# A change to a kernel

A Trainium2 kernel in Tile for eight cores. Each change is traced through the code before it is run; then its result is given, and at the end why.

## The inputs

From the reference program:

~~~python
D_MODEL = 1024
BATCH = 1
SEQ = 1024
DEPTH = 2
D_CONV = 512
CONV_WIDTH = 31
N_HEADS = 8
D_HEAD_OUT = 64
D_ATTN = N_HEADS * D_HEAD_OUT
D_MIX = D_CONV + D_ATTN
Q_LORA = 256
KV_LORA = 128
N_IDX_HEADS = 8
D_IDX = 64
TOPK_MAX = 256
N_BUCKETS = 32
MAX_DISTANCE = 128
Q_BLOCK = 128
EPS = 1e-6
SPLIT_SIZES = (D_CONV, D_CONV, D_CONV, Q_LORA, KV_LORA, D_IDX, N_IDX_HEADS, D_ATTN)
D_IN_PROJ = sum(SPLIT_SIZES)
kernel_name = "hymba_conformer_dsa_hybrid"
_drawn_inputs = setup_float32
def setup_float32(seed: int = 0) -> dict:
    key = jax.random.key(0)
    ks = jax.random.split(key, 24)
    f32 = jnp.float32
    nrm = lambda k, shape, s: jax.random.normal(k, shape, f32) * s
    return {
        "x": nrm(ks[0], (BATCH, SEQ, D_MODEL), 1.0),
        "c": nrm(ks[1], (BATCH, D_MODEL), 1.0),
        "w_ada": nrm(ks[2], (DEPTH, D_MODEL, 3 * D_MODEL), D_MODEL ** -0.5),
        "b_ada": nrm(ks[3], (DEPTH, 3 * D_MODEL), 0.02),
        "g_pre": 1.0 + nrm(ks[4], (DEPTH, D_MODEL), 0.05),
        "w_in": nrm(ks[5], (DEPTH, D_MODEL, D_IN_PROJ), D_MODEL ** -0.5),
        "conv_w": nrm(ks[6], (DEPTH, CONV_WIDTH, D_CONV), CONV_WIDTH ** -0.5),
        "conv_b": nrm(ks[7], (DEPTH, D_CONV), 0.02),
        "conv_ln_g": 1.0 + nrm(ks[8], (DEPTH, D_CONV), 0.05),
        "conv_ln_b": nrm(ks[9], (DEPTH, D_CONV), 0.02),
        "w_pw2": nrm(ks[10], (DEPTH, D_CONV, D_CONV), D_CONV ** -0.5),
        "q_norm_g": 1.0 + nrm(ks[11], (DEPTH, Q_LORA), 0.05),
        "w_uq": nrm(ks[12], (DEPTH, Q_LORA, N_HEADS * KV_LORA), Q_LORA ** -0.5),
        "w_qidx": nrm(ks[13], (DEPTH, Q_LORA, N_IDX_HEADS * D_IDX), Q_LORA ** -0.5),
        "kv_norm_g": 1.0 + nrm(ks[14], (DEPTH, KV_LORA), 0.05),
        "w_uv": nrm(ks[15], (DEPTH, N_HEADS, KV_LORA, D_HEAD_OUT), KV_LORA ** -0.5),
        "rel_bias": nrm(ks[16], (N_BUCKETS, N_HEADS), 0.5),
        "w_out": nrm(ks[17], (DEPTH, D_MIX, D_MODEL), D_MIX ** -0.5),
        "g_post": 1.0 + nrm(ks[18], (DEPTH, D_MODEL), 0.05),
    }
def setup_float32(seed=0):
    import zlib
    import numpy as np
    out = dict(_drawn_inputs(seed))
    spreads = {}
    factors = {'conv_b': 3.65, 'conv_ln_b': 4.943, 'q_norm_g': 4.189}
    for name, (base, spread) in spreads.items():
        noise = np.random.default_rng([zlib.crc32(name.encode()), seed]).standard_normal(out[name].shape)
        drawn = base * np.exp(spread * noise) if base else spread * noise
        out[name] = __import__('jax').numpy.asarray(drawn.astype(out[name].dtype))
    for name, factor in factors.items():
        out[name] = (out[name] * factor).astype(out[name].dtype)
    return out
def setup_inputs():
    return {k: jnp.asarray(v).astype(jnp.bfloat16) for k, v in setup_float32(0).items()}
~~~

## The kernel

This version passes the check below. Parts that the changes do not touch are left out, as marked.

~~~python
import contextlib
import math
import numpy as np
import ml_dtypes
from concourse import mybir
import concourse.bass as bass
from concourse.libnrt import PhysicalAddress, get_dma_mask_from_physical, logical_to_physical_core_id
F32 = mybir.dt.float32
BF = mybir.dt.bfloat16
HF = mybir.dt.float16
I32 = mybir.dt.int32
A = mybir.AluOpType
ACT = mybir.ActivationFunctionType
AX = mybir.AxisListType
GROUPS = [list(range(8))]
NB = 9
BIG = 1e30
SAFE = 80.0
NEAR = 128 + 369
def input_shard_spec():
    r8 = ("core_a", "core_b", "hbm")
    return {
        "w_ada": (None, None, r8),
        "b_ada": (None, r8),
        "conv_w": (None, None, r8),
        "conv_b": (None, r8),
    }
def _buckets(n):
    nf = np.maximum(n, 1).astype(np.float32)
    large = 16 + (np.log(nf / np.float32(16)) / np.float32(math.log(8.0)) * np.float32(16)).astype(np.int32)
    large = np.minimum(large, 31)
    return np.where(n < 16, n, large)
# ... lines 33 to 55 left out
    ident = np.eye(128, dtype=np.float32)
    return (causal.reshape(8, 128, 1024).astype(bf), onehot.astype(bf), coef, ident)
def kernel(tc, ins, outs):
    nc = tc.nc
    V, S, G, P, SP = nc.vector, nc.scalar, nc.gpsimd, nc.tensor, nc.sync
# ... lines 61 to 66 left out
    with es:
# ... lines 68 to 71 left out
        psB = es.enter_context(tc.psum_pool(name="psB", bufs=2))
        psM = es.enter_context(tc.psum_pool(name="psM", bufs=2))
        uid = [0]
        def nm(s):
            uid[0] += 1
            return f"{s}{uid[0]}"
        def ct(shape, dt, name):
            return con.tile(shape, dt, name=nm(name))
        def wt(shape, dt, tag, bufs=1):
            return wk.tile(shape, dt, name=nm(tag), tag=tag, bufs=bufs)
        def big(dt=F32):
            return psB.tile([128, 1024] if dt == F32 else [128, 2048], dt, name=nm("big"), tag="big")
        def half():
            return psB.tile([128, 512], F32, name=nm("half"), tag="big")
        def hold():
            return [psS.tile([128, 512], F32, name=nm("hold"), tag=f"hold{i}") for i in range(2)]
        def sm(dt=F32):
            return psM.tile([128, 512] if dt == F32 else [128, 1024], dt, name=nm("sm"), tag="sm")
        def flat(t):
            return t[:].rearrange("p a b -> p (a b)")
        def gather(dst, src, pat, a2a=False):
            with tc.collective(replica_groups=GROUPS, shared_outs=[dst[:]], sems=1) as cc:
                (recv,) = cc.sems
                kw = dict(rearrange=pat) if a2a else dict(repeat=pat)
                inc = cc.remote_dma_broadcast_einops(dst[:], src[:], remote_sem=recv, **kw)
                cc.wait_inc(recv, inc, acquire=[dst[:]])
        W = [{}, {}]
        WSEG = dict(cr=(1536, 1992), ua=(0, 512), ub=(512, 1024), gc=(1024, 1536), ga=(1992, 2504))
        def wcol(l, k, c0, n):
            for key, (a, b) in WSEG.items():
                if a <= c0 and c0 + n <= b:
                    return W[l][key][:, k, c0 - a:c0 - a + n]
            raise AssertionError
        def wtile(l, key, shape):
            if key in W[l]:
                return W[l][key]
            W[l][key] = wk.tile(shape, BF, name=nm(key), tag="w_" + key, bufs=1)
            return W[l][key]
# ... lines 110 to 132 left out
        SHP = dict(ada=[128, 8, 384], wqi=[128, 2, 512], wuq=[128, 2, 1024], wpw=[128, 8, 512], wuv=[128, 8, 64], wout=[128, 8, 1024])
        SHP.update({key: [128, 8, b - a] for key, (a, b) in WSEG.items()})
        def gate(l, keys, ev, eng=None):
            eng = eng or G
            for key in keys:
                t = wtile(l, key, SHP[key])
                if key in ("wpw", "wout"):
                    eng.tensor_copy(t[:, :, 0:1], ev.unsqueeze(1).to_broadcast([128, 8, 1]))
                else:
                    eng.tensor_copy(t[0:1, 0:1, 0:1], ev[0:1].unsqueeze(1))
                load(l, key)
# ... lines 144 to 147 left out
        x_row = ct([128, 1024], BF, "xrow")
        S.dma_start(out=vecA[0:8, :], in_=ins["c"].rearrange("l (j p) -> (l j) p", p=128))
        load(0, "ada")
        S.dma_start(out=identf[:], in_=d_ident[:, :])
        S.dma_start(out=vecA[8:14, :], in_=ins["b_ada"].rearrange("l (j p) -> (l j) p", p=128))
# ... lines 153 to 180 left out
        c40 = ct([128, 1], F32, "c40")
        V.memset(c40[:], 40.0)
        def const(shape, dt, name, val):
            t = ct(shape, dt, name)
            V.memset(t[:], val)
            return t
        onesH = const([128, 128], HF, "onesH", 1.0)
# ... lines 188 to 200 left out
        def warm(n, src, t=None):
            t = sm() if t is None else t
            for _ in range(n):
                P.matmul(t[:], lhsT=zt[:, 0:128], rhs=src, start=True, stop=True)
        warm(3, zt[:])
        ident = ct([128, 128], BF, "ident")
# ... lines 207 to 223 left out
        MOD = []
        def adaln_mm(l):
            pm = adaln_p(l)
            return adaln_g(l, pm)
        def adaln_p(l):
            pm = sm()
            for j in range(3):
                for k in range(8):
                    P.matmul(pm[:, j:j + 1], lhsT=W[l]["ada"][:, k, 128 * j:128 * j + 128], rhs=cact[:, k:k + 1], start=(k == 0), stop=(k == 7))
            return pm
        def adaln_g(l, pm):
            mine = ct([128, 3], F32, "mmine")
            V.tensor_tensor(mine[:], pm[:, 0:3], vA[:, 8 + 3 * l:11 + 3 * l], op=A.add)
            allm = ct([128, 8, 3], F32, "mall")
            gather(allm, mine, "R p f -> S p R f")
            return allm, mine
        def adaln_post(l, allm):
            m = allm[:].rearrange("p r j -> p (r j)")
            Ac = ct([128, 8], F32, "Ac")
            V.scalar_tensor_tensor(Ac[:], m[:, 8:16], 1.0, vB[:, 8 * l:8 * l + 8], op0=A.add, op1=A.mult)
            Gp = ct([128, 8], F32, "Gp")
            V.tensor_tensor(Gp[:], m[:, 16:24], vB[:, 16 + 8 * l:24 + 8 * l], op=A.mult)
            MOD.append((Ac, m[:, 0:8], Gp))
        T = ct([128, 8, 32], HF, "T")
        nrb = ct([33, 8], BF, "nrb")
        V.tensor_scalar(nrb[:], rb[:], -1.0, None, op0=A.mult)
        def bias_table():
            pb = half()
            P.matmul(pb[:, 0:256].rearrange("p (m h) -> p m h", h=8), lhsT=oh[:, 0:128], rhs=nrb[:].unsqueeze(1).to_broadcast([33, 32, 8]), start=True, stop=False)
            for m in range(32):
                u0 = 369 - 16 * (m // 2) - m % 2
                P.matmul(pb[:, 8 * m:8 * m + 8], lhsT=oh[:, u0:u0 + 128], rhs=rb[:], start=False, stop=(m == 31))
            S.activation(T[:], pb[:, 0:256].rearrange("p (m h) -> p h m", h=8), ACT.Copy)
# ... lines 257 to 276 left out
        XN = [pxn[k // 4][:, 128 * (k % 4):128 * (k % 4) + 128] if k < 7 else pxn[2][:, 0:128] for k in range(8)]
        for k in range(8):
            for i in range(2):
                P.matmul(XN[k], lhsT=x_row[:, 128 * k:128 * k + 128], rhs=dx[:, i, :], start=(i == 0), stop=(i == 1))
        xT = ct([128, 8, 128], F32, "xT")
        cw = ct([128, 96], F32, "cw")
        E = ct([128, 2, 32], F32, "E")
        V.memset(E[:], 0.0)
        II = ct([128, 64], BF, "II")
        V.tensor_tensor(II[:], ident[:, 0:64], ident[:, 64:128], op=A.add)
        def conv_vectors_t(pcw):
            for h in range(2):
                P.transpose(pcw[64 * h:64 * h + 64], convr[:], ident[0:96, 0:96])
        def conv_vectors():
            for l in range(2):
                V.tensor_copy(E[0:64, l, 1:32], cw[0:64, 31 * l:31 * l + 31])
                V.tensor_copy(E[64:128, l, 0:31], cw[64:128, 31 * l:31 * l + 31])
                V.tensor_scalar(LB[l][:], cw[:, 80 + 8 * l:88 + 8 * l], 40.0, None, op0=A.add)
        LB = [ct([128, 8], F32, "lnb") for _ in range(2)]
        DG = [ct([128, 16, 128], BF, "dg") for _ in range(2)]
        def conv_taps(eng, l, k0, k1):
            for k in range(k0, k1):
                for b in range(2):
                    eng.tensor_scalar(DG[l][:, k, 64 * b:64 * b + 64], II[:], E[:, l, 31 - b - 2 * k:32 - b - 2 * k], None, op0=A.mult)
        nthr = ct([128, 2], F32, "nthr")
        gr = ct([1, 40], F32, "gr")
        gk = ct([1, 2], F32, "gk")
        gmax = gmax0
        def safety_a(pgm):
            P.transpose(pgm[0:1, 320:360], gmax[:], identf[0:40, 0:40])
        def safety_b():
            bm = ct([1, 1], F32, "bm")
            V.tensor_tensor(bm[:], gr[:, 38:39], gr[:, 39:40], op=A.max)
            V.tensor_scalar(bm[:], bm[:], -2.0, SAFE, op0=A.mult, op1=A.add)
            V.tensor_scalar(bm[:], bm[:], 1e-3, None, op0=A.max)
            V.tensor_scalar(gk[:], gr[:, 36:38], 1e-6, None, op0=A.max)
            V.reciprocal(gk[:], gk[:])
            V.tensor_scalar(gk[:], gk[:], bm[:], None, op0=A.mult)
            V.tensor_tensor(gk[:], gk[:], gk[:], op=A.mult)
        def safety_c():
            pg2 = sm()
            P.matmul(pg2[:, 0:2], lhsT=onef[:], rhs=gk[:], start=True, stop=True)
            S.activation(nthr[:], pg2[:, 0:2], ACT.Copy)
        def sigmoid_tail(dst, e):
            S.activation(e, e, ACT.Ln, bias=1.0)
            S.activation(dst, e, ACT.Exp, scale=-1.0)
        for l in range(2):
            w = W[l]
            hT = wt([128, 8, 128], HF, "hT")
            wqd = wt([128, 2, 8, 128], BF, "wqd")
            def dup_wqi():
                for b in range(2):
                    V.tensor_copy(wqd[:, :, :, 64 * b:64 * b + 64], w["wqi"][:].rearrange("p k (h d) -> p k h d", h=8))
            if l == 0:
                adaln_post(0, allm0)
                src, onact = XN, (4, 5, 6)
            else:
                dup_wqi()
                rst = wt([128, 128], F32, "rst", 2)
                sq = wt([128, 8, 128], BF, "sq", 2)
                pms = sm()
                for q in range(4):
                    S.activation(sq[:, 2 * q:2 * q + 2, :], xT[:, 2 * q:2 * q + 2, :], ACT.Square)
                    for k in (2 * q, 2 * q + 1):
                        P.matmul(pms[:, 0:128], lhsT=onesD[:], rhs=sq[:, k, :], start=(k == 0), stop=(k == 7))
                px1 = big()
                for k in range(8):
                    P.transpose(px1[:, 128 * k:128 * k + 128], xT[:, k, :], identf[:])
                warm(3, sq[:, 4:8, :])
                S.activation(rst[:], pms[:, 0:128], ACT.Ln, bias=epsc[:])
                S.activation(rst[:], rst[:], ACT.Exp, scale=-0.5)
                xn = wt([128, 8, 128], F32, "wsh")
                for eng, a, b in ((V, 0, 2), (V, 2, 6), (G, 6, 8)):
                    eng.tensor_tensor(xn[:, a:b], xT[:, a:b], rst[:].unsqueeze(1).to_broadcast([128, b - a, 128]), op=A.mult)
                src, onact = [xn[:, k, :] for k in range(8)], (0, 1, 6, 7)
            Ac, Sh, Gp = MOD[l]
            for k in range(8):
                if k in onact:
                    S.activation(hT[:, k, :], src[k], ACT.Identity, scale=Ac[:, k:k + 1], bias=Sh[:, k:k + 1])
                else:
                    V.tensor_scalar(hT[:, k, :], src[k], Ac[:, k:k + 1], Sh[:, k:k + 1], op0=A.mult, op1=A.add)
            if l == 1:
                xr1 = x0
                S.activation(flat(xr1), px1[:], ACT.Copy)
                dgG = wt([128, 8, 128], HF, "oT")
                for k in range(8):
                    G.tensor_scalar(dgG[:, k, :], identh[:], Gp[:, k:k + 1], None, op0=A.mult)
            def proj(dst, c0, n=128):
                for k in range(8):
                    P.matmul(dst, lhsT=wcol(l, k, c0, n), rhs=hT[:, k, :], start=(k == 0), stop=(k == 7))
            pa = sm()
            proj(pa[0:64, 0:128], 1920, 64)
            kid = wt([128, 128], HF, "kid")
# ... lines 370 to 372 left out
            gather(kidx, kid, "R p f -> S p R f")
            pc = sm()
            proj(pc[:, 0:128], 1536)
            proj(pc[:, 128:256], 1664)
# ... lines 377 to 383 left out
            if l == 0:
                dup_wqi()
                gate(0, ("ua",), kid[:, 0:1], V)
            cqg = wt([128, 2, 128], HF, "cqg")
            for j in range(2):
# ... lines 389 to 393 left out
            S.activation(csq[:, 256:384], pk[:, 0:128], ACT.Square)
            pn = sm()
            for k in range(2):
                P.matmul(pn[:, 256:257], lhsT=csq[:, 128 * k:128 * k + 128], rhs=onesQ[:, 0:1], start=(k == 0), stop=(k == 1))
# ... lines 398 to 408 left out
            rsw = wt([128, 2], F32, "rsw")
            S.activation(rsw[:], pn[:, 256:258], ACT.Ln, bias=epsc[:])
            S.activation(rsw[:], rsw[:], ACT.Exp, scale=-0.5, bias=lnw[:])
            pq = hold()
            for h in range(8):
# ... lines 414 to 416 left out
            def proj_b(es):
                for e in es:
                    proj(pub[:, 128 * e:128 * e + 128], 512 + 128 * e)
            sg = wt([128, 12], F32, "sg")
            S.activation(sg[:], wv[:], ACT.Sign, scale=-1.0)
            aw = wt([128, 12], F32, "aw")
            S.activation(aw[:, 0:8], wv[:, 0:8], ACT.Abs, scale=rsw[:, 0:1])
            S.activation(aw[:, 8:12], wv[:, 8:12], ACT.Abs, scale=rsw[:, 1:2])
            nw = wt([128, 12], F32, "nw")
            V.tensor_scalar(nw[:, 0:8], wv[:, 0:8], rsw[:, 0:1], -1.0, op0=A.mult, op1=A.mult)
            V.tensor_scalar(nw[:, 8:12], wv[:, 8:12], rsw[:, 1:2], -1.0, op0=A.mult, op1=A.mult)
            for k in range(2):
                P.matmul(pn[:, 0:128], lhsT=onesQ[:], rhs=csq[:, 128 * k:128 * k + 128], start=(k == 0), stop=(k == 1))
            P.matmul(pn[:, 128:256], lhsT=onesKV[:], rhs=csq[:, 256:384], start=True, stop=True)
            if l == 0:
                safety_a(pn)
            proj_b((0,))
            qi = wt([128, 8, 128], HF, "qi")
            S.activation(qi[:, 0:4, :].rearrange("p a b -> p (a b)"), pq[0][:], ACT.Copy)
            V.tensor_copy(qi[:, 4:8, :].rearrange("p a b -> p (a b)"), pq[1][:])
            dgs = wt([128, 8, 128], HF, "dgs")
            ON_ACT = (0, 2, 4, 6, 7, 8, 10)
            for i, u in enumerate(ON_ACT):
                (G if i else V).tensor_scalar(dgs[:, i, :], identh[:] if u < 8 else identp[:], sg[:, u:u + 1], None, op0=A.mult)
            crs = wt([128, 256], F32, "crs")
            S.activation(crs[:], pn[:, 0:256], ACT.Ln, bias=epsc[:])
            if l == 0:
                S.activation(gr[:], pn[0:1, 320:360], ACT.Copy)
            S.activation(crs[:], crs[:], ACT.Exp, scale=-0.5)
            kvm = wt([128, 128], HF, "kvm")
            V.tensor_tensor(kvm[:], kvw[:], crs[:, 128:256], op=A.mult)
            sc = hold()
            kf = kidx[:].rearrange("p r (j i) -> p j r i", i=16)
            bufs = [sm(), half()]
            sge = wt([128, 512], F32, "sge")
            sgm = wt([128, 512], F32, "sgm")
            def score_unit(u, buf):
                if u < 8:
                    P.matmul(buf[:], lhsT=qi[:, u, :], rhs=kf[:, 0:4], start=True, stop=True)
                else:
                    P.matmul(buf[:], lhsT=qp[:, u - 8, :], rhs=kf[:, 4:8], start=True, stop=True)
                rl = wt([128, 512], HF, "rl", 6)
                if u in ON_ACT:
                    S.activation(rl[:], buf[:], ACT.Relu, scale=aw[:, u:u + 1])
                else:
                    V.tensor_scalar(rl[:], buf[:], 0.0, nw[:, u:u + 1], op0=A.max, op1=A.mult)
                return rl
            def score_acc(u, rl):
                lhsT = dgs[:, ON_ACT.index(u), :] if u in ON_ACT else (identh[:] if u < 8 else identp[:])
                P.matmul(sc[u // 8][:], lhsT=lhsT, rhs=rl[:], start=(u in (0, 8)), stop=(u in (7, 11)))
            tt = wt([128, NB + 1], F32, "tt")
# ... lines 468 to 475 left out
            for n in range(12):
                if n == 2:
# ... lines 478 to 480 left out
                    if l == 0:
                        safety_b()
                    else:
                        conv_taps(V, 1, 7, 9)
                    qp = wt([128, 4, 128], HF, "qp")
# ... lines 486 to 489 left out
                    if l == 0:
                        G.tensor_copy(causal[0:1, 0:1], kvT[0:1, 0, 0:1])
                        SP.dma_start(out=causal[:], in_=d_causal[bass.ds(pid, 1)].rearrange("a b c -> (a b) c"))
                        gate(0, ("wuq", "gc"), kvT[:, 0, 0:1])
                    asend = wt([128, 8, 66], HF, "asend")
                    G.memset(asend[:, :, 0:2], 0.0)
                    G.tensor_copy(kvP[:].rearrange("p j i r b -> p j r i b"), kvT[:].rearrange("p r (j i b) -> p j r i b", i=8, b=2))
                    if l == 0:
                        conv_taps(G, 0, 0, 8)
                    bufs.append(sm())
                if n == 3:
                    S.activation(sge[:], pub[:], ACT.Exp, scale=-1.0)
                if n == 4:
                    V.tensor_scalar(sge[:], sge[:], 1e15, None, op0=A.min)
                    bufs.append(half())
                if n == 6:
                    pua = half()
                    for e in range(4):
                        proj(pua[:, 128 * e:128 * e + 128], 128 * e)
                    S.activation(sge[:], sge[:], ACT.Ln, bias=1.0)
                    S.activation(sgm[:], sge[:], ACT.Exp, scale=-1.0)
                    if l == 0:
                        conv_taps(V, 0, 8, 11)
                    else:
                        conv_taps(V, 1, 9, 14)
                if n == 8:
                    for q in range(2):
                        for b in range(2):
                            qs = slice(64 * q, 64 * q + 64)
                            V.tensor_tensor(asend[64 * b:64 * b + 64, q::2, 2:66], pua[qs].rearrange("p (e i) -> p e i", e=4)[:, :, b::2], sgm[qs, :].rearrange("p (e i) -> p e i", e=4)[:, :, b::2], op=A.mult)
                    ar = wt([128, 8, 66], HF, "ar")
                    gather(ar, asend, "R P S F -> S P R F", a2a=True)
                    if l == 0:
                        gate(0, ("ga",), ar[:, 0, 2:3])
                    else:
                        gate(1, ("wpw", "wuv", "wout"), ar[:, 0, 2:3])
                seq.append((n, score_unit(n, bufs[(0, 1, 2, 0, 3, 2, 0, 3, 2, 0, 3, 2)[n]])))
                while len(seq) > 2:
                    score_acc(*seq.pop(0))
                if n == 10:
                    S.activation(junk[:, 0:512], sc[0][:], ACT.Square, accum_out=s2[:, 0:1])
            conv_taps(V, l, (11, 14)[l], 16)
            for u in seq:
                score_acc(*u)
            S.activation(junk[:, 512:1024], sc[1][:], ACT.Square, accum_out=s2[:, 1:2])
            st = wt([128, 1], F32, "st")
            V.tensor_tensor(st[:], s2[:, 0:1], s2[:, 1:2], op=A.add)
            inv = wt([128, 1], F32, "inv")
            cc1 = wt([128, 1], F32, "cc1")
            S.activation(st[:], st[:], ACT.Ln, bias=tiny[:])
            S.activation(inv[:], st[:], ACT.Exp, scale=-0.5, bias=ln64[:])
            S.activation(cc1[:], st[:], ACT.Exp, scale=0.5, bias=ln101[:])
            hs = wt([128, 1024], HF, "hs")
            wsh = wt([128, 1024], F32, "wsh")
# ... lines 544 to 547 left out
            def search_pass(k):
                V.tensor_scalar(junkh[:], hs[:], tt[:, k:k + 1], None, op0=A.is_le, op1=A.add, accum_out=cnt[:, k:k + 1])
                if k < NB - 1:
                    V.tensor_tensor(bm2[:, k:k + 1], tt[:, k:k + 1], coef[:, 14 + k:15 + k], op=A.subtract)
                V.tensor_scalar(uu[:, k:k + 1], cnt[:, k:k + 1], 255.5, coef[:, 13 + k:14 + k], op0=A.is_lt, op1=A.mult)
                V.tensor_tensor(tt[:, k + 1:k + 2], uu[:, k:k + 1], bm2[:, k:k + 1] if k < NB - 1 else tt[:, k:k + 1], op=A.add)
            for k in range(NB):
                search_pass(k)
            graw = wt([128, 1024], F32, "graw")
            gts = wt([128, 1024], F32, "gts")
            def gate_mm(g):
                cs = slice(512 * g, 512 * g + 512)
                pgt = half()
                for j in range(4):
                    proj(pgt[:, 128 * j:128 * j + 128], (1024, 1992)[g] + 128 * j)
                S.activation(graw[:, cs], pgt[:], ACT.Relu, bias=c40[:])
            def gate_sig(g):
                cs = slice(512 * g, 512 * g + 512)
                S.activation(gts[:, cs], graw[:, cs], ACT.Exp, scale=-1.0, bias=c40[:])
                sigmoid_tail(gts[:, cs], gts[:, cs])
            def gate_mul(g):
                cs = slice(512 * g, 512 * g + 512)
                G.tensor_scalar(graw[:, cs], graw[:, cs], -40.0, 1.0, op0=A.add, op1=A.mult)
                G.tensor_tensor(gts[:, cs], gts[:, cs], graw[:, cs], op=A.mult)
            pq2 = big()
            for h in range(8):
                for k in range(2):
                    P.matmul(pq2[:, 128 * h:128 * h + 128], lhsT=w["wuq"][:, k, 128 * h:128 * h + 128], rhs=cq[:, k, :], start=(k == 0), stop=(k == 1))
            qT = wt([128, 8, 128], HF, "qT")
            S.activation(flat(qT), pq2[:], ACT.Copy, scale=128.0 ** -0.5)
            Pj = []
            def logits(j):
                n = 128 - 16 * j
                pl = big()
                pe = wt([128, 8, n], BF, f"P{j}")
                for g in range(2):
                    o = pl[:, 512 * g:512 * g + 4 * n].rearrange("p (h m) -> p h m", h=4)
                    P.matmul(o, lhsT=kvP[:, j].rearrange("p i r b -> p (i r b)"), rhs=qT[:, 4 * g:4 * g + 4, 16 * j:128], start=True, stop=False)
                    P.matmul(o[:, :, 0:min(n, 32)], lhsT=identh[:], rhs=T[:, 4 * g:4 * g + 4, 0:min(n, 32)], start=False, stop=True)
                S.activation(pe[:].rearrange("p (g h) m -> p g (h m)", g=2), pl[:].rearrange("p (g x) -> p g x", g=2)[:, :, 0:4 * n], ACT.Exp)
                Pj.append(pe)
            qsq = wt([128, 8, 128], BF, "qsq")
            S.activation(flat(qsq), flat(qT), ACT.Square)
            pcv = sm()
            pcv3 = pcv[:].rearrange("p (r i) -> p r i", r=8)
            for k in range(16):
                a, b = k // 8, k % 8
                P.matmul(pcv3[:, b:8, :], lhsT=DG[l][:, k, :], rhs=ar[:, 0:8 - b, 2 - a:66 - a], start=(k == 0), stop=False)
                if b:
                    P.matmul(pcv3[:, 0:b, :], lhsT=DG[l][:, k, :], rhs=ar[:, 8 - b:8, 1 - a:65 - a], start=False, stop=(k == 15))
            yc = wt([128, 8, 64], HF, "yc")
            S.activation(flat(yc), pcv[:], ACT.Identity, bias=cw[:, 62 + l:63 + l])
            yr = wt([128, 8, 64], HF, "yr")
            gather(yr, yc, "R P S F -> S P R F", a2a=True)
            if l == 0:
                gate(1, ("ada",), yr[:, 0, 0:1])
                gate(0, ("wpw", "wuv"), yr[:, 0, 0:1])
                gate(0, ("wout",), yr[:, 0, 0:1])
            logits(0)
            if l == 0:
                safety_c()
            pqn = sm()
            for h in range(8):
                P.matmul(pqn[:, h:h + 1], lhsT=qsq[:, h, :], rhs=one128[:], start=True, stop=True)
            qn = wt([128, 8], F32, "qn")
            S.activation(qn[:], pqn[:, 0:8], ACT.Copy)
            fcm = wt([128, 8], BF, "fcm")
            G.tensor_scalar(fcm[:], qn[:], nthr[:, l:l + 1], None, op0=A.is_le)
            ysq = wt([128, 8, 64], BF, "ysq")
            S.activation(flat(ysq), flat(yr), ACT.Square)
            logits(1)
            pst = sm()
            for s in range(8):
                P.matmul(pst[:, 0:64], lhsT=onesLN[:], rhs=yr[:, s, :], start=(s == 0), stop=(s == 7))
            for s in range(8):
                P.matmul(pst[:, 64:128], lhsT=onesLN[:], rhs=ysq[:, s, :], start=(s == 0), stop=(s == 7))
            mu = wt([128, 2, 64], F32, "mu")
            S.activation(flat(mu), pst[:, 0:128], ACT.Copy)
            mu2 = wt([128, 64], F32, "mu2")
            G.tensor_tensor(mu2[:], mu[:, 0], mu[:, 0], op=A.mult)
# ... lines 628 to 630 left out
            yl = wt([128, 8, 64], F32, "yl")
            G.tensor_tensor(yl[:], yr[:], mu[:, 0].unsqueeze(1).to_broadcast([128, 8, 64]), op=A.subtract)
            logits(2)
            P.matmul(pqn[0:1, 16:24], lhsT=one128[:], rhs=fcm[:], start=True, stop=True)
            fsum = wt([1, 1], F32, "fsum")
            fj = wt([1, 8], F32, "fj")
            S.activation(fj[:], pqn[0:1, 16:24], ACT.Copy, accum_out=fsum[:])
            S.activation(var[:], var[:], ACT.Ln, bias=epsc[:])
            rln = wt([128, 64], F32, "rln")
            S.activation(rln[:], var[:], ACT.Exp, scale=-0.5)
            yl2 = wt([128, 8, 64], F32, "yl2")
            G.tensor_tensor(yl2[:], yl[:], rln[:].unsqueeze(1).to_broadcast([128, 8, 64]), op=A.mult)
            flg = wt([1, 1], I32, "flg")
            G.tensor_scalar(flg[:], fsum[:], 8 * 128.0 * 128.0 - 0.5, None, op0=A.is_lt)
            G.tensor_tensor(yl2[:], yl2[:], cw[:, 64 + 8 * l:72 + 8 * l].unsqueeze(2).to_broadcast([128, 8, 64]), op=A.mult)
            ya = wt([128, 8, 64], F32, "yl")
            G.tensor_tensor(ya[:], yl2[:], LB[l][:].unsqueeze(2).to_broadcast([128, 8, 64]), op=A.add)
            for q in range(2):
                S.activation(wsh[:, 512 * q:512 * q + 512], sc[q][:], ACT.Identity, bias=cc1[:])
            gate_mm(0)
            gate_sig(0)
            gate_mm(1)
            if l == 0:
                pada = adaln_p(1)
            logits(3)
            pkt = sm(HF)
            for j in range(8):
                P.transpose(pkt[:, 128 * j:128 * j + 128], kvP[:, j].rearrange("p i r b -> p (i r b)"), identh[:])
            kv = wt([128, 8, 128], HF, "kv")
            S.activation(flat(kv), pkt[:], ACT.Copy)
            logits(4)
            py = hold()
            warm(1, zt[:], py[0])
            for j in (5, 6, 7):
                logits(j)
            gate_mul(0)
            S.activation(flat(ya), flat(ya), ACT.Relu)
            yse = wt([128, 512], F32, "sge")
            S.activation(yse[:], flat(ya), ACT.Exp, scale=-1.0, bias=c40[:])
            ysg = wt([128, 512], F32, "sgm")
            sigmoid_tail(ysg[:], yse[:])
            yv = wt([128, 8, 64], HF, "yv")
            warm(2, zt[:], py[0])
            ymix = wt([128, 8, 128], HF, "ymix")
            def conv_mix():
                for h in range(2):
                    for e in range(4):
                        for s in range(8):
                            P.matmul(py[h][:, 64 * e:64 * e + 64], lhsT=w["wpw"][64 * h:64 * h + 64, s, 128 * e:128 * e + 128], rhs=yv[64 * h:64 * h + 64, s, :], start=(s == 0), stop=(s == 7))
            def conv_gate(h):
                V.tensor_tensor(ymix[:, 0:4, h::2], py[h][:, 0:256].rearrange("p (e i) -> p e i", e=4), gts[:, 0:512].rearrange("p (e i) -> p e i", e=4)[:, :, h::2], op=A.mult)
            def out_proj(k0, tiles):
                for t in tiles:
                    if l == 0:
                        for m in (2 * t, 2 * t + 1):
                            for k in range(k0, k0 + 4):
                                P.matmul(py4[t][:, 128 * (m % 2):128 * (m % 2) + 128], lhsT=w["wout"][:, k, 128 * m:128 * m + 128], rhs=ymix[:, k, :], start=(k == 0 and m % 2 == 0), stop=(k == 7 and m % 2 == 1))
                    else:
                        for k in range(k0, k0 + 4):
                            P.matmul(py4[t], lhsT=ymix[:, k, :], rhs=w["wout"][:, k, 256 * t:256 * t + 256], start=(k == 0), stop=(k == 7))
            cm = wt([128, NB + 1], F32, "cm")
            V.tensor_scalar(cm[:], cnt[:], 255.5, 1e6, op0=A.is_lt, op1=A.mult)
            V.tensor_tensor(cm[:], cm[:], cnt[:], op=A.add)
            ysel = wt([128, 1024], F32, "ysel")
            V.scalar_tensor_tensor(ysel[:], hs[:], tt[:, NB:NB + 1], wsh[:], op0=A.is_le, op1=A.mult)
            ex = wt([128, 1], F32, "ex")
            V.tensor_reduce(ex[:], cm[:], axis=AX.X, op=A.min)
            V.tensor_scalar(ex[:], ex[:], -256.0, 7.0, op0=A.add, op1=A.min)
            y8 = wt([128, 8], F32, "y8")
            V.max(y8[:], ysel[:])
            oh8 = wt([128, 8], F32, "oh8")
            thr = wt([128, 1], F32, "thr")
            V.scalar_tensor_tensor(oh8[:], coef[:, 4:12], ex[:], y8[:], op0=A.is_equal, op1=A.mult, accum_out=thr[:])
            V.tensor_tensor(thr[:], thr[:], coef[:, 3:4], op=A.max)
            mk = wt([128, 8, 8, 8, 2], BF, "mk")
            for g in range(2):
                V.tensor_scalar(mk[:, 4 * g:4 * g + 4].rearrange("p j i r b -> p j r i b"), wsh[:, 512 * g:512 * g + 512].rearrange("p (j r i b) -> p j r i b", j=4, r=8, b=2), thr[:], None, op0=A.is_le)
            if l == 0:
                allm1, _ = adaln_g(1, pada)
            V.scalar_tensor_tensor(flat(yv), flat(ya), -40.0, ysg[:], op0=A.add, op1=A.mult)
            mT = wt([128, 8, 128], BF, "mT")
            for g in range(2):
                pm = sm(BF)
                for j in range(4 * g, 4 * g + 4):
                    P.transpose(pm[:, 128 * (j % 4):128 * (j % 4) + 128], mk[:, j].rearrange("p i r b -> p (i r b)"), ident[:])
                S.activation(mT[:, 4 * g:4 * g + 4].rearrange("p a b -> p (a b)"), pm[:, 0:512], ACT.Copy)
            if l == 0:
                gate(1, ("cr", "wqi", "ub", "ua", "wuq"), allm1[:, 0, 0:1])
            conv_mix()
            rv = nc.values_load(flg[0:1, 0:1], min_val=0, max_val=1)
            with tc.If(rv > 0):
                neg = wt([128, 8, 128], BF, "junk")
                V.tensor_scalar(neg[:], mT[:], -1.0, BIG, op0=A.add, op1=A.mult)
                run = wt([128, 8, 128], F32, "ysel")
                V.memset(run[:], -BIG)
                def masked_logits(j, shift):
                    n = 128 - 16 * j
                    pl = big()
                    for g in range(2):
                        o = pl[:, 512 * g:512 * g + 4 * n].rearrange("p (h m) -> p h m", h=4)
                        P.matmul(o, lhsT=kvP[:, j].rearrange("p i r b -> p (i r b)"), rhs=qT[:, 4 * g:4 * g + 4, 16 * j:128], start=True, stop=False)
                        if shift is not None:
                            P.matmul(o, lhsT=oneb[:], rhs=shift[:, 4 * g:4 * g + 4, 16 * j:128], start=False, stop=False)
                        P.matmul(o[:, :, 0:min(n, 32)], lhsT=identh[:], rhs=T[:, 4 * g:4 * g + 4, 0:min(n, 32)], start=False, stop=True)
                    ml = wt([128, 8, n], F32, "wsh")
                    for g in range(2):
                        V.tensor_tensor(ml[:, 4 * g:4 * g + 4], pl[:, 512 * g:512 * g + 4 * n].rearrange("p (h m) -> p h m", h=4), neg[:, j, 16 * j:128].unsqueeze(1).to_broadcast([128, 4, n]), op=A.add)
                    return ml
                for j in range(8):
                    ml = masked_logits(j, None)
                    V.tensor_tensor(run[:, :, 16 * j:128], run[:, :, 16 * j:128], ml[:], op=A.max)
                mx = wt([128, 8], F32, "fmx")
                for g in range(2):
                    pr = half()
                    for h in range(4):
                        P.transpose(pr[:, 128 * h:128 * h + 128], run[:, 4 * g + h, :], identf[:])
                    V.tensor_reduce(mx[:, 4 * g:4 * g + 4], pr[:].rearrange("p (h m) -> p h m", h=4), axis=AX.X, op=A.max)
                V.tensor_scalar(mx[:], mx[:], -1.0, None, op0=A.mult)
                shift = wt([1, 8, 128], BF, "fsh")
                for g in range(2):
                    pr = half()
                    for h in range(4):
                        P.transpose(pr[0:1, 128 * h:128 * h + 128], mx[:, 4 * g + h:4 * g + h + 1], identf[:])
                    V.tensor_copy(shift[:, 4 * g:4 * g + 4].rearrange("p a b -> p (a b)"), pr[0:1, :])
                for j in range(8):
                    ml = masked_logits(j, shift)
                    S.activation(Pj[j][:], ml[:], ACT.Exp)
            if l == 0:
                pxt = sm(BF)
                for k in range(8):
                    P.transpose(pxt[:, 128 * k:128 * k + 128], x_row[:, 128 * k:128 * k + 128], ident[:])
                S.activation(flat(xT), pxt[:], ACT.Copy)
            else:
                gR = flat(DG[0]).bitcast(F32)
                for q in range(2):
                    pG = sm()
                    P.matmul(pG[:], lhsT=onesH[:], rhs=dgG[:, 4 * q:4 * q + 4, :], start=True, stop=True)
                    S.activation(gR[:, 512 * q:512 * q + 512], pG[:], ACT.Copy)
            gate_sig(1)
            gate_mul(1)
            if l == 0:
                gate(1, ("gc", "ga"), gts[:, 512:513])
            po = [half(), half()]
            psu = sm()
            for j in range(8):
                V.tensor_tensor(Pj[j][:], Pj[j][:], mT[:, j, 16 * j:128].unsqueeze(1).to_broadcast([128, 8, 128 - 16 * j]), op=A.mult)
            for h in range(2):
                conv_gate(h)
            for j in range(8):
                n = 128 - 16 * j
                for g in range(2):
                    P.matmul(psu[64 * g:64 * g + 64, :].rearrange("p (h m) -> p h m", h=4)[:, :, 16 * j:128], lhsT=ones1[:], rhs=Pj[j][:, g::2, :], start=(j == 0), stop=(j == 7))
                for g in range(2):
                    P.matmul(po[g][:].rearrange("p (h m) -> p h m", h=4)[:, :, 16 * j:128], lhsT=kv[:, j, :], rhs=Pj[j][:, 4 * g:4 * g + 4, :], start=(j == 0), stop=(j == 7))
            rsum = wt([128, 512], F32, "rsum")
            for q in range(2):
                qs = slice(256 * q, 256 * q + 256)
                S.activation(rsum[:, qs], psu[:, qs], ACT.Ln)
                S.activation(rsum[:, qs], rsum[:, qs], ACT.Exp, scale=-1.0)
            py4 = [py[0][:, 0:256], py[1][:, 0:256]]
            oT = wt([128, 8, 128], BF, "oT")
            of = flat(oT)
            out_proj(0, (0, 1))
            pu2 = sm()
            for q in range(2):
                V.tensor_copy(of[:, 512 * q:512 * q + 512], po[q][:])
                for h in range(4 * q, 4 * q + 4):
                    b0 = 64 * (h % 2)
                    P.matmul(pu2[b0:b0 + 64, 128 * (h // 2):128 * (h // 2) + 128], lhsT=w["wuv"][:, h, :], rhs=oT[:, h, :], start=True, stop=True)
                V.tensor_tensor(rsum[:, 256 * q:256 * q + 256], rsum[:, 256 * q:256 * q + 256], gts[:, 512 + 256 * q:768 + 256 * q], op=A.mult)
            for q in range(2):
                V.tensor_tensor(ymix[:, 4 + 2 * q:6 + 2 * q, :].rearrange("p a b -> p (a b)"), pu2[:, 256 * q:256 * q + 256], rsum[:, 256 * q:256 * q + 256], op=A.mult)
            py4 += [half()[:, 0:256], half()[:, 0:256]]
            out_proj(0, (2, 3))
            if l == 1:
                alls = [wk.tile([128, 8, 512], BF, name=nm("alls"), tag="w_" + key, bufs=1)[:, :, 0:256] for key in ("ua", "ub", "gc", "ga")]
                for t in alls:
                    G.memset(t.bitcast(F32), 0.0)
            out_proj(4, range(4))
            if l == 0:
                conv_taps(G, 1, 0, 7)
                adaln_post(1, allm1)
                sq2 = wt([128, 8, 128], BF, "sq", 2)
                pms2 = sm()
                z = wt([128, 8, 128], HF, "xnh")
                for t in range(4):
                    k0 = 2 * t
                    S.activation(sq2[:, k0:k0 + 2], py4[t].rearrange("p (a b) -> p a b", a=2), ACT.Square)
                    for k in (k0, k0 + 1):
                        P.matmul(pms2[:, 0:128], lhsT=onesD[:], rhs=sq2[:, k, :], start=(k == 0), stop=(k == 7))
                        if k < 6:
                            V.tensor_scalar(z[:, k, :], py4[t][:, 128 * (k % 2):128 * (k % 2) + 128], Gp[:, k:k + 1], None, op0=A.mult)
                S.activation(z[:, 6, :], py4[3][:, 0:128], ACT.Copy, scale=Gp[:, 6:7])
                S.activation(z[:, 7, :], py4[3][:, 128:256], ACT.Copy, scale=Gp[:, 7:8])
                warm(6, sq2[:, 4:8, :])
                rst2 = wt([128, 128], F32, "rst", 2)
                S.activation(rst2[:], pms2[:, 0:128], ACT.Ln, bias=epsc[:])
                rsth = wt([128, 128], HF, "rsth")
                S.activation(rsth[:], rst2[:], ACT.Exp, scale=-0.5)
                xN = ct([128, 8, 128], F32, "xT")
                rb2 = rsth[:].unsqueeze(1).to_broadcast([128, 2, 128])
                for kind, t in ((0, 0), (0, 1), (1, 0), (0, 2), (1, 1), (1, 2), (0, 3), (1, 3)):
                    qs, eng = slice(2 * t, 2 * t + 2), G if t == 3 else V
                    if kind == 0:
                        eng.tensor_tensor(z[:, qs], z[:, qs], rb2, op=A.mult)
                    else:
                        eng.tensor_tensor(xN[:, qs], z[:, qs], xT[:, qs], op=A.add)
                x0, xT = xT, xN
            else:
                ssq = wt([128, 4], F32, "ssq")
                junk = wt([128, 1024], BF, "junk")
                tmp = wt([128, 1024], F32, "ysel")
                for q in range(4):
                    cs = slice(256 * q, 256 * q + 256)
                    S.activation(junk[:, cs], py4[q], ACT.Square, accum_out=ssq[:, q:q + 1])
                    V.tensor_tensor(tmp[:, cs], py4[q], gR[:, cs], op=A.mult)
                rs1 = wt([128, 1], F32, "rs1")
                V.tensor_reduce(rs1[:], ssq[:], axis=AX.X, op=A.add)
                S.activation(rs1[:], rs1[:], ACT.Ln, scale=1.0 / 1024, bias=epsc[:])
                S.activation(rs1[:], rs1[:], ACT.Exp, scale=-0.5)
                orow = outs[0][0].rearrange("(i r b) d -> i b r d", r=8, b=2)
                fins = []
                for q in range(4):
                    cs = slice(256 * q, 256 * q + 256)
                    fin = ct([128, 256], BF, "fin")
                    V.scalar_tensor_tensor(fin[:], tmp[:, cs], rs1[:], flat(xr1)[:, cs], op0=A.mult, op1=A.add)
                    fins.append(fin)
                with tc.collective(replica_groups=GROUPS, shared_outs=alls, sems=4) as cc:
# ... lines 859 to 870 left out
                for q in range(4):
                    for b in range(2):
                        (SP if b == 0 else S).dma_start(out=orow[:, b, :, 256 * q:256 * q + 256], in_=alls[q][b::2])
~~~

## The check

Each version is built for the chip and then run in the instruction-level simulator with its race detector on. The run must end, and the outputs must be finite and agree with the reference within bounds. A version can fail by a data race, a semaphore race, a deadlock, NaN or inf, wrong values, a read of memory that it has not written, or a refusal by the build. The simulator fills memory that was never written with NaN and refuses most reads of bytes that still belong to an earlier tile. Tile gives a tile its slot at its first write; tiles of one tag take their slots in the order in which the code first writes them, while other ready work may be reordered; a deadlock over slots is found when the kernel is built.

## Change 1, to the kernel above

~~~diff
--- before.py
+++ after.py
@@ -522,7 +522,7 @@
                     if l == 0:
                         gate(0, ("ga",), ar[:, 0, 2:3])
                     else:
-                        gate(1, ("wpw", "wuv", "wout"), ar[:, 0, 2:3])
+                        gate(1, ("wpw", "wuv"), ar[:, 0, 2:3])
                 seq.append((n, score_unit(n, bufs[(0, 1, 2, 0, 3, 2, 0, 3, 2, 0, 3, 2)[n]])))
                 while len(seq) > 2:
                     score_acc(*seq.pop(0))
@@ -602,7 +602,7 @@
             if l == 0:
                 gate(1, ("ada",), yr[:, 0, 0:1])
                 gate(0, ("wpw", "wuv"), yr[:, 0, 0:1])
-                gate(0, ("wout",), yr[:, 0, 0:1])
+            gate(l, ("wout",), yr[:, 0, 0:1])
             logits(0)
             if l == 0:
                 safety_c()
@@ -648,29 +648,36 @@
             for q in range(2):
                 S.activation(wsh[:, 512 * q:512 * q + 512], sc[q][:], ACT.Identity, bias=cc1[:])
             gate_mm(0)
-            gate_sig(0)
             gate_mm(1)
             if l == 0:
                 pada = adaln_p(1)
             logits(3)
+            S.activation(flat(ya), flat(ya), ACT.Relu)
+            yse = wt([128, 512], F32, "sge")
+            S.activation(yse[:], flat(ya), ACT.Exp, scale=-1.0, bias=c40[:])
+            ysg = wt([128, 512], F32, "sgm")
+            sigmoid_tail(ysg[:], yse[:])
             pkt = sm(HF)
             for j in range(8):
                 P.transpose(pkt[:, 128 * j:128 * j + 128], kvP[:, j].rearrange("p i r b -> p (i r b)"), identh[:])
             kv = wt([128, 8, 128], HF, "kv")
             S.activation(flat(kv), pkt[:], ACT.Copy)
             logits(4)
+            P.addr_align(256, max_nops=0)
             py = hold()
             warm(1, zt[:], py[0])
             for j in (5, 6, 7):
                 logits(j)
-            gate_mul(0)
-            S.activation(flat(ya), flat(ya), ACT.Relu)
-            yse = wt([128, 512], F32, "sge")
-            S.activation(yse[:], flat(ya), ACT.Exp, scale=-1.0, bias=c40[:])
-            ysg = wt([128, 512], F32, "sgm")
-            sigmoid_tail(ysg[:], yse[:])
             yv = wt([128, 8, 64], HF, "yv")
+            if l == 0:
+                pxt = big(BF)
+                for k in range(8):
+                    P.transpose(pxt[:, 128 * k:128 * k + 128], x_row[:, 128 * k:128 * k + 128], ident[:])
             warm(2, zt[:], py[0])
+            if l == 1:
+                pG = big()
+                for q in range(2):
+                    P.matmul(pG[:, 512 * q:512 * q + 512], lhsT=onesH[:], rhs=dgG[:, 4 * q:4 * q + 4, :], start=True, stop=True)
             ymix = wt([128, 8, 128], HF, "ymix")
             def conv_mix():
                 for h in range(2):
@@ -688,6 +695,7 @@
                     else:
                         for k in range(k0, k0 + 4):
                             P.matmul(py4[t], lhsT=ymix[:, k, :], rhs=w["wout"][:, k, 256 * t:256 * t + 256], start=(k == 0), stop=(k == 7))
+            rv = nc.values_load(flg[0:1, 0:1], min_val=0, max_val=1)
             cm = wt([128, NB + 1], F32, "cm")
             V.tensor_scalar(cm[:], cnt[:], 255.5, 1e6, op0=A.is_lt, op1=A.mult)
             V.tensor_tensor(cm[:], cm[:], cnt[:], op=A.add)
@@ -716,8 +724,12 @@
                 S.activation(mT[:, 4 * g:4 * g + 4].rearrange("p a b -> p (a b)"), pm[:, 0:512], ACT.Copy)
             if l == 0:
                 gate(1, ("cr", "wqi", "ub", "ua", "wuq"), allm1[:, 0, 0:1])
+            if l == 0:
+                S.activation(flat(xT), pxt[:, 0:1024], ACT.Copy)
+            else:
+                gR = flat(DG[0]).bitcast(F32)
+                S.activation(gR, pG[:], ACT.Copy)
             conv_mix()
-            rv = nc.values_load(flg[0:1, 0:1], min_val=0, max_val=1)
             with tc.If(rv > 0):
                 neg = wt([128, 8, 128], BF, "junk")
                 V.tensor_scalar(neg[:], mT[:], -1.0, BIG, op0=A.add, op1=A.mult)
@@ -755,49 +767,40 @@
                 for j in range(8):
                     ml = masked_logits(j, shift)
                     S.activation(Pj[j][:], ml[:], ACT.Exp)
-            if l == 0:
-                pxt = sm(BF)
-                for k in range(8):
-                    P.transpose(pxt[:, 128 * k:128 * k + 128], x_row[:, 128 * k:128 * k + 128], ident[:])
-                S.activation(flat(xT), pxt[:], ACT.Copy)
-            else:
-                gR = flat(DG[0]).bitcast(F32)
-                for q in range(2):
-                    pG = sm()
-                    P.matmul(pG[:], lhsT=onesH[:], rhs=dgG[:, 4 * q:4 * q + 4, :], start=True, stop=True)
-                    S.activation(gR[:, 512 * q:512 * q + 512], pG[:], ACT.Copy)
-            gate_sig(1)
-            gate_mul(1)
+            for g in range(2):
+                gate_sig(g)
+                gate_mul(g)
             if l == 0:
                 gate(1, ("gc", "ga"), gts[:, 512:513])
             po = [half(), half()]
             psu = sm()
             for j in range(8):
                 V.tensor_tensor(Pj[j][:], Pj[j][:], mT[:, j, 16 * j:128].unsqueeze(1).to_broadcast([128, 8, 128 - 16 * j]), op=A.mult)
-            for h in range(2):
-                conv_gate(h)
             for j in range(8):
                 n = 128 - 16 * j
                 for g in range(2):
                     P.matmul(psu[64 * g:64 * g + 64, :].rearrange("p (h m) -> p h m", h=4)[:, :, 16 * j:128], lhsT=ones1[:], rhs=Pj[j][:, g::2, :], start=(j == 0), stop=(j == 7))
                 for g in range(2):
                     P.matmul(po[g][:].rearrange("p (h m) -> p h m", h=4)[:, :, 16 * j:128], lhsT=kv[:, j, :], rhs=Pj[j][:, 4 * g:4 * g + 4, :], start=(j == 0), stop=(j == 7))
+            for h in range(2):
+                conv_gate(h)
             rsum = wt([128, 512], F32, "rsum")
+            py4 = [py[0][:, 0:256], py[1][:, 0:256]]
+            oT = wt([128, 8, 128], BF, "oT")
+            of = flat(oT)
+            out_proj(0, (0,))
+            pu2 = sm()
+            V.tensor_copy(of[:, 0:512], po[0][:])
+            S.activation(of[:, 512:1024], po[1][:], ACT.Copy)
             for q in range(2):
                 qs = slice(256 * q, 256 * q + 256)
                 S.activation(rsum[:, qs], psu[:, qs], ACT.Ln)
                 S.activation(rsum[:, qs], rsum[:, qs], ACT.Exp, scale=-1.0)
-            py4 = [py[0][:, 0:256], py[1][:, 0:256]]
-            oT = wt([128, 8, 128], BF, "oT")
-            of = flat(oT)
-            out_proj(0, (0, 1))
-            pu2 = sm()
-            for q in range(2):
-                V.tensor_copy(of[:, 512 * q:512 * q + 512], po[q][:])
                 for h in range(4 * q, 4 * q + 4):
                     b0 = 64 * (h % 2)
                     P.matmul(pu2[b0:b0 + 64, 128 * (h // 2):128 * (h // 2) + 128], lhsT=w["wuv"][:, h, :], rhs=oT[:, h, :], start=True, stop=True)
-                V.tensor_tensor(rsum[:, 256 * q:256 * q + 256], rsum[:, 256 * q:256 * q + 256], gts[:, 512 + 256 * q:768 + 256 * q], op=A.mult)
+                V.tensor_tensor(rsum[:, qs], rsum[:, qs], gts[:, 512 + 256 * q:768 + 256 * q], op=A.mult)
+            out_proj(0, (1,))
             for q in range(2):
                 V.tensor_tensor(ymix[:, 4 + 2 * q:6 + 2 * q, :].rearrange("p a b -> p (a b)"), pu2[:, 256 * q:256 * q + 256], rsum[:, 256 * q:256 * q + 256], op=A.mult)
             py4 += [half()[:, 0:256], half()[:, 0:256]]
~~~

### Trace

1. Hunks, in order.
 (a) `n == 8`: layer 1's gate loses `"wout"` (tag `w_wout`).
 (b) After `gather(yr, yc, ...)`: `gate(l, ("wout",), yr[:, 0, 0:1])` now runs for both layers.
 (c) `gate_sig(0)` and `gate_mul(0)` leave the logits phase. The `ya` Relu, `yse` (tag `sge`) and `ysg` (tag `sgm`) move up after `logits(3)`. `P.addr_align(256, max_nops=0)` is new. `pxt = big(BF)` (l=0) and `pG = big()` (l=1) are taken after `logits(7)`.
 (d) `values_load` moves ahead of `cm`.
 (e) The evacuations of `pxt` into `xT` and of `pG` into `gR` go before `conv_mix()`.
 (f) Both gates' sigmoids and products go in a loop after the `If`. `conv_gate` goes behind the `psu`/`po` matmuls in the text. `py4`, `oT` and `of` are defined earlier, `out_proj(0, (0, 1))` is split around the `pu2` work, and `po[1]` is copied by ScalarE.

2. Hunks (a) and (b). Is layer 1's `wout` written before `out_proj` reads `w["wout"]`? `w = W[l]` is the same dict that `wtile` fills, and the gate comes well before the first `out_proj`. The event `yr[:, 0, 0:1]` is [128,1], so `ev.unsqueeze(1).to_broadcast([128, 8, 1])` has the shape of `t[:, :, 0:1]`. `yr` is written by the gather just above. GpSimd reads SBUF HF and writes SBUF BF. Tag `w_wout` has one slot, and layer 0's last reader is `out_proj(4, range(4))` in the previous iteration, so the write order of the tag is layer 0, then layer 1. The body of `load` is left out; its call keeps the same arguments. Layer 0's three gates keep their order. Closed by the placement of the `gate(l, ...)` line.

3. The `ya` move. `ya` (tag `yl`) is written by `G.tensor_tensor(ya[:], yl2[:], LB[l]...)` before the `wsh` activations, so Relu after `logits(3)` has its input. Are `sge` and `sgm` free? Their earlier tiles are last used by `sgm` inside `asend` at `n == 8`, before the gather of `ar`. The later reader is `V.scalar_tensor_tensor(flat(yv), flat(ya), -40.0, ysg[:], ...)`, still below. ScalarE waits here for GpSimd's `ya`, which needs `rln`, an earlier ScalarE instruction. No cycle results.

4. `P.addr_align(256, max_nops=0)`. It names no tile, so it carries no data. The Trainium skill does not say what this call does. Its name speaks of an instruction address, and with zero allowed nops it can hardly add work. Whether the builder takes it inside the scheduled region stays open as a small risk of refusal.

5. PSUM space and the `big` tag. `big` is 128 × 4 KiB in each of two slots, that is four banks; `sm` has two banks and `hold` two, eight in all. `big(BF)` is [128,2048] × 2 B = 4096 B, the tag's own size. First writes in order: `logits(5)`, `logits(6)`, `logits(7)`, then `pxt` or `pG`. With slots 0 and 1 alternating, `pxt` needs the slot of an earlier `pl`, released by its Exp. The next takers are `masked_logits` and the `pr = half()` tiles in the `If`, then `po` (two `half()`). Must anything that takes a slot finish before `pxt` is evacuated? The evacuation follows the `mT` activations on ScalarE. Those need `pm` (tag `sm`), `mk`, `thr`, `ysel` and no `big` tile. So `pxt` is released without any later `big` write, and no slot cycle arises.

6. Tag `sm`, layer 0. Order: `pqn`, `pst`, `pada`, `pkt`, `pm` (g=0), `pm` (g=1), then `psu`, `pu2`. `pada` is read by `adaln_g(1, pada)`, whose V instruction stands before the first `pm` transpose. `pkt` is read by the `kv` copy. The former `pxt`/`pG` tiles are gone from the tag, which only loosens it. Nothing waits backwards.

7. Contents of `pxt` and `pG`. Transposes k = 0, 3, 7 write BF columns 0:128, 384:512, 896:1024; the last byte is 2048, one bank. A transpose with even-length unit-step runs, each starting on a 4-byte boundary, lands in place by the Trainium skill's PSUM page. The copy reads `pxt[:, 0:1024]`, exactly the columns written, into `flat(xT)` of 8 × 128. For `pG`, q=0 writes columns 0:512 and q=1 writes 512:1024, one 2 KiB bank each, both with `start=True`. `S.activation(gR, pG[:])` reads two banks after both writes; `logits` already reads across both halves of one tile, and the advanced-details page of the Trainium skill allows reading several PSUM banks in one instruction. `gR` is DG[0]: 16 × 128 × 2 B = 4096 B = 1024 F32, equal to `pG`. DG[0]'s last reader is layer 0's convolution; layer 1's taps go to DG[1].

8. `dgG` shares tag `oT` with the later `oT`. In layer 1, does `oT`'s first write come before `pG` has read `dgG`? The first write is `V.tensor_copy(of[:, 0:512], po[0][:])`, after `pG`'s matmuls in code and behind their release. Closed.

9. `values_load`. Its `flg` is written by `G.tensor_scalar(flg[:], fsum[:], ...)` after `logits(2)`, so the value exists. `flg` depends on `fsum`, from `pqn` and `fcm`; none of these needs an instruction below the new position. Could the loaded value be lost before `tc.If(rv > 0)`? Between stand VectorE work, the layer 0 gather, gates, the transposes into `pm` with the `mT` activations, the evacuations of `pxt` and `pG`, and `conv_mix`; none names `rv` or rewrites `flg`. Layer 1's `flg` comes after layer 0's `If`. How many registers the gather takes is not printed, so a small doubt stays.

10. The gates. `gate_mm(0)` and `gate_mm(1)` still fill all 1024 columns of `graw`, and `pgt` is released by each Relu. In the loop, g=0: Exp of `graw[:, 0:512]` into `gts`, Ln and Exp in `sigmoid_tail`, then GpSimd subtracts 40 in place and multiplies; g=1 the same for 512:1024. Does any reader of `gts` come earlier? Readers are `gate(1, ("gc", "ga"), gts[:, 512:513])`, `conv_gate` and the `rsum` product, all below the loop. Layer 1's `gc` tile is claimed only after layer 0's projections have read the old one.

11. `conv_gate` and `out_proj`. `conv_gate(0)` and `(1)` read `py[0]`, `py[1]` columns 0:256 and write `ymix[:, 0:4, h::2]`. `out_proj(0, (0,))` then reads `ymix[:, k, :]` for k = 0..3 and overwrites `py[0]`, so it waits for the VectorE read; `out_proj(0, (1,))` does the same for `py[1]`. Both come after `conv_gate` in the text. `py4` has two entries before index 0 or 1 is used, and the list is extended before `out_proj(0, (2, 3))`.

12. Accumulation while split. Layer 0, t=0: m=0, k=0 starts and clears the bank's bits; m=1, k=0 finds them clear and overwrites; the k=4..7 pass adds. The `pu2` matmuls between lie in an `sm` bank, so they cannot clear `hold` bits. t=1 starts in its own bank. Layer 1 starts each of its 256-column groups once per bank.

13. `oT` and `rsum`. V writes `of` 0:512 from `po[0]`, ScalarE writes 512:1024 from `po[1]`, two different `big` slots and so different banks. q=0 uses heads 0..3 and q=1 heads 4..7, each after its half. `rsum[:, qs]` is written by Ln and Exp before the product; `qs` equals the old slice. `psu` finishes at j=7 before Ln. The final `half()` pair waits for both copies, which are issued earlier.

14. Weighing. No operand loses its writer and no slot order closes a cycle. The riskiest new access is the `big` slot held by `pxt`/`pG` across the mask phase; it is closed by `S.activation(flat(xT), pxt[:, 0:1024], ACT.Copy)` and its `gR` twin ahead of the `If` and of `po`. The remaining doubts are the alignment call and the longer life of `rv`. The forecast is a pass.

Verdict before the run: it passes the check (chance of passing: 84 in 100).

### Result

The version passed the check.

## Why change 1 passed

A near version deadlocked:

~~~text
concourse.bass_interp.DeadlockException: Deadlock detected!
Tile big208_1185 (needed by I-1180, BassTileConditionalBlock from kernel.py::728) is waiting for a slot of tag 'big' of pool 'psB' (bufs=2); only 1 of that tag's slots is held (by big187_1037), but this control-flow block can't start until as many are free as its body uses.
If the tiles on a line above must be live at the same time, raise bufs= for their tag or give some of them another tag.
Core 0, ins I-1372, InstActivation from kernel.py::766 deadlocked waiting for instruction I-1180, BassTileConditionalBlock from kernel.py::728 to start in instruction I-1372
[cut]
~~~

From that version to this one (the hunks that bear on the fault; 4 others are left out):

~~~diff
--- before.py
+++ after.py
@@ -724,6 +725,10 @@
             if l == 0:
                 gate(1, ("cr", "wqi", "ub", "ua", "wuq"), allm1[:, 0, 0:1])
+            if l == 0:
+                S.activation(flat(xT), pxt[:, 0:1024], ACT.Copy)
+            else:
+                gR = flat(DG[0]).bitcast(F32)
+                S.activation(gR, pG[:], ACT.Copy)
             conv_mix()
-            rv = nc.values_load(flg[0:1, 0:1], min_val=0, max_val=1)
             with tc.If(rv > 0):
                 neg = wt([128, 8, 128], BF, "junk")
@@ -763,9 +768,4 @@
                     ml = masked_logits(j, shift)
                     S.activation(Pj[j][:], ml[:], ACT.Exp)
-            if l == 0:
-                S.activation(flat(xT), pxt[:, 0:1024], ACT.Copy)
-            else:
-                gR = flat(DG[0]).bitcast(F32)
-                S.activation(gR, pG[:], ACT.Copy)
             for g in range(2):
                 gate_sig(g)
~~~

The place most likely to break is tag `big` of `psB` (`bufs=2`) at `tc.If(rv > 0)`. The body takes `big` tiles in `masked_logits` and `half()`. By the message, the block cannot start until as many slots are free as its body uses, and it was refused with only one slot held, so it needs both.

`pxt` (layer 0) or `pG` (layer 1) takes one of the two slots after `logits(7)`. In this version `S.activation(flat(xT), pxt[:, 0:1024], ACT.Copy)` and `S.activation(gR, pG[:], ACT.Copy)` stand before `conv_mix()` and the `If`. They need the matmuls or transposes and nothing from the block, so the slot comes free and the block can start.

The near version had these activations after the block. There the last reader of the held tile waited for the block, while the block waited for that tile's slot. The message shows both halves: `big208_1185` waits with `big187_1037` holding one slot, and InstActivation I-1372 waits for I-1180, the conditional block, to start. By the hunk headers, line 728 of the near version is `with tc.If(rv > 0):` and line 766 is `S.activation(flat(xT), pxt[:, 0:1024], ACT.Copy)`, so I-1372 is layer 0's copy. The message does not name its source, but `pxt` is the only `big` tile taken before the block whose last reader stood after it, so `big187_1037` is `pxt`. The kernel before the change was protected because its `pxt` and `pG` came from `sm()`, after the block.

On a chip. No chip run of this version is shown, and a pass in the simulator leaves that open.

The trace in hindsight. The forecast was right. Steps 5 and 14 decided it: they put the evacuation before any later `big` write and "ahead of the `If` and of `po`". The block's demand for both slots at once was not stated; the order closes it anyway.

Step 10 is false in "Readers are `gate(1, ("gc", "ga"), gts[:, 512:513])`, `conv_gate` and the `rsum` product": `G.tensor_tensor(gts[:, cs], gts[:, cs], graw[:, cs], op=A.mult)` reads it too, as does `sigmoid_tail`, both inside the loop. Nothing breaks.

The result settles the doubts left open in steps 4 and 9: the build accepted `addr_align` and the earlier `values_load`. Step 2 rested on `load`, which is left out.

To carry over. When a PSUM tile is kept across a Tile `If` whose body uses the same tag, check that enough slots for the whole body are free at its start; where they are not, put the held tile's last reader before the block, raise `bufs=` for the tag or give some of the tiles another tag.
